# A change to a kernel

A Trainium2 kernel in Tile. Each change is traced through the code before it is run; then its result is given, and at the end why.

## The inputs

From the reference program:

~~~python
D_MODEL = 2048
BATCH = 1
SEQ = 256
DEPTH = 1
DEC_BATCH = 8
DEC_SEQ = 1
PAST_LEN = 1024
PAGE_SIZE = 128
N_HEADS = 16
N_KV_HEADS = 4
HEAD_DIM = 64
Q_PER_KV = N_HEADS // N_KV_HEADS
D_ATTN = N_HEADS * HEAD_DIM
D_KV = N_KV_HEADS * HEAD_DIM
WINDOW = 128
SSD_HEADS = 32
SSD_HEAD_DIM = 64
D_SSD = SSD_HEADS * SSD_HEAD_DIM
SSD_GROUPS = 4
HEADS_PER_GROUP = SSD_HEADS // SSD_GROUPS
D_STATE = 128
SSD_CONV = 4
SSD_CHUNK = 128
CONV_DIM = D_SSD + 2 * SSD_GROUPS * D_STATE
D_MIX = D_ATTN + D_SSD
IN_SPLITS = (D_ATTN, D_ATTN + D_KV, D_ATTN + 2 * D_KV, D_ATTN + 2 * D_KV + D_SSD,
             D_ATTN + 2 * D_KV + D_SSD + CONV_DIM)
D_IN = D_ATTN + 2 * D_KV + D_SSD + CONV_DIM + SSD_HEADS
N_MEM = 256
MEM_HEADS = 4
MEM_HEAD_DIM = 128
D_XATTN = MEM_HEADS * MEM_HEAD_DIM
D_FF = 11 * D_MODEL // 4
FFN_CONV = 3
EPS = 1e-6
kernel_name = 'hymba_swa_ssd_memxattn_convffn_step'
~~~

## The kernel

This version passes the check below. Parts that the changes do not touch are left out, as marked.

~~~python
from contextlib import ExitStack
import concourse.bass as bass
import concourse.tile as tile
from concourse import mybir
from concourse._compat import with_exitstack
F32 = mybir.dt.float32
F32R = mybir.dt.float32r
AF = mybir.ActivationFunctionType
ALU = mybir.AluOpType
AX = mybir.AxisListType
PSUM = bass.MemoryType.PSUM
D = 2048
KB = D // 128
TP, TS = 256, 8
T = TP + TS
EPS = 1e-6
DFF = 5632
FB = DFF // 128
NEG = -1e30
_PC = {}
def _cols():
    o = 0
    for name, n in (
        ("g_mix", KB), ("g_cross", KB), ("g_mem", KB), ("g_ffn", KB), ("g_ssd", KB), ("d_skip", KB),
        ("gq", 1), ("gk", 1), ("gcq", 1), ("gck", 1), ("sink_s", 1), ("sink_p", 16), ("a_bc", 32),
        ("cw", 4 * 24), ("cb", 24), ("fw", 3 * 88), ("fb", 88),
    ):
        _PC[name] = (o, o + n)
        o += n
    return o
NPC = _cols()
C_ID, C_ONE, C_BLK, C_TRI, C_HM, C_MASK, C_M4, C_SUM = 0, 128, 256, 384, 512, 640, 896, 900
NCST = 932
@with_exitstack
def hybrid_decoder_step_kernel(ctx: ExitStack, tc: tile.TileContext, I, O):
    nc = tc.nc
    V, S, P, PE = nc.vector, nc.scalar, nc.gpsimd, nc.tensor
    cpool = ctx.enter_context(tc.tile_pool(name="cpool", bufs=1))
    wpool = ctx.enter_context(tc.tile_pool(name="wpool", bufs=2))
    apool = ctx.enter_context(tc.tile_pool(name="apool", bufs=1))
    ps = ctx.enter_context(tc.tile_pool(name="ps", bufs=4, space=PSUM))
    banks = {"mm": 3, "s": 1, "t": 2, "x": 1, "y": 1}
    def psum(tag):
        return ps.tile([128, 512], F32, tag=tag, name=tag, bufs=banks[tag])
    def T3(pool, n, dt=F32, tag=None, name=None, bufs=None):
        return pool.tile([128, n, T], dt, tag=tag, name=name or tag, bufs=bufs)
    NPART, WBUFS = 1024, 4
    def raw_part(n=NPART):
        return wpool.tile([128, n], F32, tag="wraw", name="wraw", bufs=4)
    def weights(src, n=2048, into=None):
        out = []
        with tc.high_priority():
            for o in range(0, n, NPART):
# ... lines 54 to 58 left out
                else:
                    hi = wpool.tile([128, w], F32R, tag="whi", name="whi", bufs=WBUFS)
                    lo = wpool.tile([128, w], F32R, tag="wlo", name="wlo", bufs=WBUFS)
# ... lines 62 to 64 left out
        return out
    def split(hi, lo, x, g=None):
        if g is None:
            return S.copy(out=hi, in_=x), V.tensor_tensor(out=lo, in0=x, in1=hi.bitcast(F32), op=ALU.subtract)
        return (S.activation(out=hi, in_=x, func=AF.Copy, scale=g),
                V.scalar_tensor_tensor(out=lo, in0=x, scalar=g, in1=hi.bitcast(F32), op0=ALU.mult, op1=ALU.subtract))
    def mm3(out, wh, wl, xh, xl, start, stop):
        PE.matmul(out, wh, xh, start=start, stop=False)
        PE.matmul(out, wh, xl, start=False, stop=False)
        PE.matmul(out, wl, xh, start=False, stop=stop)
    def proj(units, acts, evac, n=T, nb=2, tag="mm"):
        outs = [psum(t) for t in (tag if isinstance(tag, list) else [tag] * nb)]
        for ui, (src, act) in enumerate(zip(units, acts)):
# ... lines 78 to 92 left out
    def quarters(name):
        return [T3(apool, 4, tag="R", name=f"{name}{i}", bufs=4) for i in range(4)]
    xT = quarters("xT")
    par = cpool.tile([128, NPC], F32, name="par")
    cst = cpool.tile([128, NCST], F32, name="cst")
    hcol = cpool.tile([32, 2], F32, name="hcol")
    wdt = T3(apool, 8, F32, "C", "wdt").rearrange("p a t -> p (a t)")[:, 0:512].rearrange("p (k c) -> p k c", c=32)
    w_in = I["w_in"]
    small = ctx.enter_context(tc.tile_pool(name="small", bufs=2))
    A = []
    for h in range(2):
        A.append((T3(apool, 8, F32R, "A", f"xh{h}", 4), T3(apool, 8, F32R, "A", f"xl{h}", 4)))
    def load_x(k, n):
        nc.sync.dma_start(out=xT[k // 4][:, k % 4:k % 4 + n, :], in_=I["xT"][:, k:k + n, :])
    def x_of(k):
        return xT[k // 4][:, k % 4, :], par[:, k:k + 1]
    def x_hi(k):
        x, g = x_of(k)
        return S.activation(out=A[k // 8][0][:, k % 8, :], in_=x, func=AF.Copy, scale=g)
    def x_lo(k):
        x, g = x_of(k)
        return V.scalar_tensor_tensor(out=A[k // 8][1][:, k % 8, :], in0=x, scalar=g, in1=A[k // 8][0][:, k % 8, :].bitcast(F32),
                                      op0=ALU.mult, op1=ALU.subtract)
    def unit_part(o=None):
        raw = raw_part()
        return (raw, *(wpool.tile([128, NPART], F32R, tag=t, name=t, bufs=WBUFS) for t in ("whi", "wlo")))
    pre = []
    def w_load(k, n, on=nc.sync):
        if k % 4 == 0:
            pre.append(unit_part())
        c = 256 * (k % 4)
        on.dma_start(out=pre[k // 4][0][:, c:c + 256 * n], in_=w_in[k // 8][:, 256 * (k % 8):256 * (k % 8 + n)])
    def w_piece(k, n):
        return (w[:, 256 * (k % 4):256 * (k % 4 + n)] for w in pre[k // 4])
    def w_hi(k, n):
        raw, hi, _ = w_piece(k, n)
        S.copy(out=hi, in_=raw)
    def w_lo(k, n):
        raw, hi, lo = w_piece(k, n)
        return V.tensor_tensor(out=lo, in0=raw, in1=hi.bitcast(F32), op=ALU.subtract)
    acc0 = small.tile([128, T], F32, tag="acc", bufs=1, name="acc0")
    table = small.tile([128, 1], F32, tag="r", bufs=2, name="table")
    dt_ps = psum("mm")
    first = [psum("t") for _ in range(2)]
    warm = psum("x")
    with tc.manual_schedule(engines={mybir.EngineType.SP, mybir.EngineType.PE, mybir.EngineType.Activation, mybir.EngineType.DVE}):
        V.memset(acc0, 0.0)
        load_x(0, 1)
        S.dma_start(out=par[:, 0:16], in_=I["par"][:, 0:16])
        w_load(0, 1, S)
        load_x(1, 1)
        w_load(1, 1, S)
        S.activation(out=table, in_=acc0[:, 0:1], func=AF.Copy)
        for _ in range(4):
            PE.matmul(warm[:, :T], acc0[:, 0:128], acc0, start=True, stop=True)
        for k in (2, 4, 6):
            load_x(k, 2)
            w_load(k, 2)
        for k in (0, 1):
            x_hi(k)
            raw, hi, _ = w_piece(k, 1)
            V.tensor_copy(out=hi, in_=raw)
            x_lo(k)
            w_lo(k, 1)
        for k in (2, 4, 6):
            x_hi(k)
            w_hi(k, 2)
            x_hi(k + 1)
            x_lo(k)
            w_lo(k, 2)
            x_lo(k + 1)
        w_load(8, 4)
# ... lines 165 to 170 left out
        for k in (8, 12):
            x_hi(k)
            w_hi(k, 4)
            for i in range(1, 4):
                x_hi(k + i)
            x_lo(k)
            w_lo(k, 4)
            for i in range(1, 4):
                x_lo(k + i)
        V.tensor_tensor(out=wdt, in0=wdt, in1=par[:, 0:16].unsqueeze(2).broadcast_to([128, KB, 32]), op=ALU.mult)
        for k in (16, 20):
            w_load(k, 4)
            w_hi(k, 4)
            wlast = w_lo(k, 4)
        nc.sync.dma_start(out=cst, in_=I["cst"])
        nc.sync.dma_start(out=par[:, 16:], in_=I["par"][:, 16:])
        nc.sync.dma_start(out=hcol, in_=I["hcol"])
        def first_k(k):
            wh, wl = (w.rearrange("p (k c) -> p k c", c=256)[:, k % 4, :] for w in pre[k // 4][1:])
            xh, xl = (a[:, k % 8, :] for a in A[k // 8])
            for i, (w, x) in enumerate(((wh, xh), (wh, xl), (wl, xh))):
                for m in range(2):
                    PE.matmul(first[m][:, :T], w[:, m * 128:(m + 1) * 128], x, start=k + i == 0, stop=k == KB - 1 and i == 2)
        def dt_round(r):
            for j in range(4):
                k = 4 * r + j
                PE.matmul(dt_ps[32 * j:32 * j + 32, :T], wdt[:, k, :], xT[k // 4][:, k % 4, :], start=r == 0, stop=r == 3)
        for k in range(KB):
            first_k(k)
# ... lines 200 to 202 left out
    def pc(name, i=0, n=1):
        o = _PC[name][0]
        return par[:, o + i:o + i + n]
    ident = cst[:, C_ID:C_ID + 128]
    ones = cst[:, C_ONE:C_ONE + 128]
    blk64 = cst[:, C_BLK:C_BLK + 128]
    tri = cst[:, C_TRI:C_TRI + 128]
    hm = cst[:, C_HM:C_HM + 128]
    maskb = cst[:, C_MASK:C_MASK + 256]
    eps = cpool.tile([128, 1], F32, name="eps")
    V.memset(eps, EPS)
    def tr(out, in_):
        k = in_.shape[0]
        PE.transpose(out, in_, cst[0:k, C_ID:C_ID + k])
    def rms(out, ss, n):
        S.activation(out=out, in_=ss, func=AF.Sqrt, bias=eps[0:out.shape[0]], scale=1.0 / n)
        V.reciprocal(out=out, in_=out)
    def sumsq(acc, x, first, w=T, on=P):
        if first:
            S.activation(out=acc, in_=x, func=AF.Square)
        else:
            sq = small.tile([128, T], F32, tag="sq", name="sq")
            S.activation(out=sq[:, :w], in_=x, func=AF.Square)
            on.tensor_tensor(out=acc, in0=acc, in1=sq[:, :w], op=ALU.add)
    def total(acc, n, name, w=T, pool=None):
        p = psum("y")
        PE.matmul(p[:, :w], ones, acc, start=True, stop=True)
        r = pool.tile([128, w], F32, name=name) if pool else small.tile([128, w], F32, tag="r", name=name, bufs=2)
        rms(r, p[:, :w], n)
        return r
    def col_rms(acc, name):
        p = psum("y")
        for c in range(2):
            PE.matmul(p[:, c:c + 1], acc[:, c * 128:c * 128 + 128], ones[:, 0:1], start=True, stop=True)
        t = cpool.tile([128, 2, 2], F32, name=name)
        rms(t[:, 0], p[:, 0:2], D)
        V.scalar_tensor_tensor(out=t[:, 1], in0=t[:, 0], scalar=1.0 / 128, in1=t[:, 0], op0=ALU.mult, op1=ALU.mult)
        return t
    cwh = pc("cw", 0, 120)
    V.tensor_scalar(out=cwh, in0=pc("cw", 0, 120), scalar1=0.5, scalar2=None, op0=ALU.mult)
    gq8 = cpool.tile([128, 1], F32, name="gq8")
    V.tensor_scalar(out=gq8, in0=pc("gq"), scalar1=0.125, scalar2=None, op0=ALU.mult)
    gssd = cpool.tile([128, KB], F32, name="gssd")
    V.tensor_scalar(out=gssd, in0=pc("g_ssd", 0, KB), scalar1=0.5, scalar2=None, op0=ALU.mult)
    gcq = cpool.tile([128, 1], F32, name="gcqs")
    V.tensor_scalar(out=gcq, in0=pc("gcq"), scalar1=128 ** -0.5, scalar2=None, op0=ALU.mult)
    sw = [T3(apool, 8, tag="B", name=f"sw{i}", bufs=4) for i in range(2)]
    with tc.issue_after(wlast.ins):
        for i in range(2):
            for j in range(2):
                S.activation(out=sw[i][:, 4 * j:4 * j + 4, :], in_=xT[2 * i + j], func=AF.Square)
            V.tensor_tensor(out=sw[i][:, 0:4, :], in0=sw[i][:, 0:4, :], in1=sw[i][:, 4:8, :], op=ALU.add)
    V.tensor_tensor(out=sw[0][:, 0:4, :], in0=sw[0][:, 0:4, :], in1=sw[1][:, 0:4, :], op=ALU.add)
    V.tensor_tensor(out=sw[0][:, 0:2, :], in0=sw[0][:, 0:2, :], in1=sw[0][:, 2:4, :], op=ALU.add)
    V.tensor_tensor(out=acc0, in0=sw[0][:, 0, :], in1=sw[0][:, 1, :], op=ALU.add)
    r0 = total(acc0, D, "r0")
    mix = ExitStack()
    mp = mix.enter_context(tc.tile_pool(name="mp", bufs=1))
    dram_la = tc.dram_tile([2, 32, 128], F32, name="dram_la")
    dram_ds = tc.dram_tile([32, 16], F32, name="dram_ds")
    dram_bc = tc.dram_tile([2, 32, 128], F32, name="dram_bc")
    t6 = apool.tile([32, 6, T], F32, tag="B", name="t6", bufs=4)
    t6n = iter(range(6))
    def t32(name):
        return t6[:, next(t6n), :]
    dtr = t32("dtr")
    with tc.high_priority():
        dt4 = small.tile([128, T], F32, tag="raw", name="dt4")
        V.tensor_tensor(out=dt4, in0=dt_ps[:, :T], in1=r0, op=ALU.mult)
    dt_sum = psum("x")
    PE.matmul(dt_sum[0:32, :T], cst[:, C_SUM:C_SUM + 32], dt4, start=True, stop=True)
    V.tensor_scalar(out=dtr, in0=dt_sum[0:32, :T], scalar1=hcol[:, 0:1], scalar2=None, op0=ALU.add)
    pair = [0]
    def in_pair(evac):
        i = pair[0]
        pair[0] += 1
        if i:
            proj([pre2 if i == 1 else w_in[2 * i], w_in[2 * i + 1]], A, evac, tag="t" if i > 13 and i % 2 else "mm")
        else:
            for m in range(2):
                with tc.high_priority():
                    evac(m, first[m][:, :T])
    cpast = apool.tile([128, 3, 24, 8], F32, tag="B", name="cpast", bufs=4)
    nc.sync.dma_start(out=cpast, in_=I["cpast"])
    kv = apool.tile([128, 2080], F32, tag="B", name="kv", bufs=4)
    kbd = kv[:, 0:1024].rearrange("p (a b c) -> p a b c", a=2, b=2)
    kn = kv[:, 1024:1552].rearrange("p (a t) -> p a t", a=2)
    vT = kv[:, 1552:2080].rearrange("p (a t) -> p a t", a=2)
    P.memset(kbd, 0.0)
    kcT = apool.tile([128, 16, 129], F32, tag="B", name="kcT", bufs=4)
    nc.sync.dma_start(out=kcT, in_=I["kcT"])
    vc = apool.tile([128, 16, 128], F32, tag="B", name="vc", bufs=4)
    nc.sync.dma_start(out=vc, in_=I["vc"])
    zz = apool.tile([128, 2, 4 * 136], F32, tag="B", name="zz", bufs=4)
    P.memset(zz, 0.0)
    zd = zz[:, :, 0:512].rearrange("p w (i c) -> p w i c", c=32)
    def zdiag(w, hs=slice(0, 128)):
        return zz[hs, w].rearrange("p (t x) -> p t x", x=136)[:, :, 0:128].rearrange("p t (j c) -> p t j c", c=32)
    qT = attn = T3(apool, 8, tag="C", name="attn")
    def headnorm(pm, r, gain, dst, red, n, w):
        raw = small.tile([128, T], F32, tag="raw", name="raw")
        with tc.high_priority():
            V.tensor_tensor(out=raw[:, :w], in0=pm, in1=r, op=ALU.mult)
        def side():
            sq = small.tile([128, T], F32, tag="sq", name="sq")
            S.activation(out=sq[:, :w], in_=raw[:, :w], func=AF.Square)
            p = psum("t")
            PE.matmul(p[:, :w], red, sq[:, :w], start=True, stop=True)
            rms(sq[:, :w], p[:, :w], n)
            V.scalar_tensor_tensor(out=dst, in0=raw[:, :w], scalar=gain, in1=sq[:, :w], op0=ALU.mult, op1=ALU.mult)
        return side
    def norm_pair(r, gain, dsts, red, n):
        sides = []
        in_pair(lambda m, pm: sides.append(headnorm(pm, r, gain, dsts[m], red, n, T)))
        for s in sides:
            s()
    norm_pair(r0, pc("gk"), [kn[:, m, :] for m in range(2)], blk64, 64)
    for pp in range(2):
        for h in range(2):
            hs = slice(64 * h, 64 * h + 64)
            S.activation(out=kbd[hs, pp, h, :], in_=kn[hs, pp, 0:TP], func=AF.Copy, scale=gq8[hs])
        V.tensor_copy(out=kcT[:, 8 * pp:8 * pp + 8, 128], in_=kn[:, pp, TP:T])
    nc.sync.dma_start(out=O["swa_k"], in_=kn[:, :, 128:256])
    nc.sync.dma_start(out=O["swa_ks"], in_=kcT)
    in_pair(lambda m, pm: V.tensor_tensor(out=vT[:, m, :], in0=pm, in1=r0, op=ALU.mult))
    nc.sync.dma_start(out=O["swa_v"], in_=vT[:, :, 128:])
    nc.sync.dma_start(out=O["swa_vs"], in_=vc)
    vn = mp.tile([128, 2, 2, 128], F32, name="vn")
    p = psum("y")
    for c in range(2):
        for pp in range(2):
            tr(p[:, (2 * c + pp) * 128:(2 * c + pp) * 128 + 128], vT[:, pp, c * 128:c * 128 + 128])
    S.copy(out=vn.rearrange("p a b c -> p (a b c)"), in_=p)
    ea = t32("ea")
    S.activation(out=ea, in_=dtr, func=AF.Abs)
    S.activation(out=ea, in_=ea, func=AF.Exp, scale=-1.0)
    s1 = t32("s1")
    V.tensor_scalar(out=s1, in0=ea, scalar1=2.0, scalar2=None, op0=ALU.add)
    V.reciprocal(out=s1, in_=s1)
    V.tensor_tensor(out=s1, in0=ea, in1=s1, op=ALU.mult)
    s2 = t32("s2")
    V.tensor_tensor(out=s2, in0=s1, in1=s1, op=ALU.mult)
    q = t32("q")
    V.tensor_scalar(out=q, in0=s2, scalar1=1.0 / 17, scalar2=None, op0=ALU.mult)
    for c in (15, 13, 11, 9, 7, 5, 3):
        V.scalar_tensor_tensor(out=q, in0=q, scalar=1.0 / c, in1=s2, op0=ALU.add, op1=ALU.mult)
    V.scalar_tensor_tensor(out=q, in0=q, scalar=1.0, in1=s1, op0=ALU.add, op1=ALU.mult)
    V.tensor_scalar(out=dtr, in0=dtr, scalar1=0.0, scalar2=None, op0=ALU.max)
    dtT = t32("dtT")
    V.scalar_tensor_tensor(out=dtT, in0=q, scalar=2.0, in1=dtr, op0=ALU.mult, op1=ALU.add)
    acol = mp.tile([32, 1], F32, name="acol")
    S.activation(out=acol, in_=hcol[:, 1:2], func=AF.Exp)
    V.tensor_scalar(out=acol, in0=acol, scalar1=-1.0, scalar2=None, op0=ALU.mult)
    abc = mp.tile([128, 32], F32, name="abc")
    S.activation(out=abc, in_=pc("a_bc", 0, 32), func=AF.Exp)
    V.tensor_scalar(out=abc, in0=abc, scalar1=-1.0, scalar2=None, op0=ALU.mult)
    dtn = mp.tile([128, 2, 32], F32, name="dtn")
    p = psum("x")
    for c in range(2):
        tr(p[:, c * 32:c * 32 + 32], dtT[:, c * 128:c * 128 + 128])
    V.tensor_copy(out=dtn, in_=p[:, :64].rearrange("p (c h) -> p c h", c=2))
    dtan = mp.tile([128, 2, 32], F32, name="dtan")
    V.tensor_tensor(out=dtan, in0=dtn, in1=abc.unsqueeze(1).broadcast_to([128, 2, 32]), op=ALU.mult)
    p = psum("x")
    dtan2 = dtan.rearrange("p c h -> p (c h)")
    PE.matmul(p[:, 0:64], tri, dtan2, start=True, stop=True)
    PE.matmul(p[:, 64:128], ones, dtan2, start=True, stop=True)
    for c in range(2):
        PE.matmul(p[0:32, 128 + c * 128:256 + c * 128], dtan[:, c, :], tri, start=True, stop=True)
    la = mp.tile([128, 64], F32, name="la")
    V.tensor_copy(out=la, in_=p[:, 0:64])
    de = mp.tile([128, 2, 32], F32, name="de")
    de2 = de.rearrange("p c h -> p (c h)")
    V.tensor_tensor(out=de2, in0=p[:, 64:128], in1=la, op=ALU.subtract)
    S.activation(out=de2, in_=de2, func=AF.Exp)
    V.tensor_tensor(out=de, in0=de, in1=dtn, op=ALU.mult)
    d1 = mp.tile([128, 32], F32, name="d1")
    S.activation(out=d1, in_=p[:, 96:128], func=AF.Exp)
    ring = []
    for i in range(3):
        u = mp.tile([128, 3 + T], F32, name=f"u{i}")
        P.memset(u[:, 0:3], 0.0)
        ring.append(u)
    ringn = [0]
    def next_u():
        ringn[0] += 1
        return ring[ringn[0] % 3]
    laT = next_u()[0:32, 3:259]
    V.tensor_copy(out=laT, in_=p[0:32, 128:384])
    nc.sync.dma_start(out=dram_la.rearrange("c h l -> h c l"), in_=laT.rearrange("p (c l) -> p c l", c=2))
    dsm = mp.tile([32, 2, 8], F32, name="dsm")
    V.tensor_copy(out=dsm[:, 0, :], in_=dtT[:, TP:T])
    S.activation(out=dsm[:, 1, :], in_=dtT[:, TP:T], func=AF.Exp, scale=acol)
    nc.sync.dma_start(out=dram_ds, in_=dsm.rearrange("p a b -> p (a b)"))
    ysam = mp.tile([128, KB, 8], F32, name="ysam")
    zsam = mp.tile([128, KB, 8], F32, name="zsam")
    dsb = cpool.tile([128, KB, 16], F32, name="dsb")
    xds = cpool.tile([128, KB, 8], F32, name="xds")
# ... lines 401 to 404 left out
    nsink = mp.tile([128, 16], F32, name="nsink")
    V.tensor_scalar(out=nsink, in0=pc("sink_p", 0, 16), scalar1=-1.0, scalar2=None, op0=ALU.mult)
    def attn_prompt(j, rq, nrq):
        pp = j // 4
        for c in range(2):
            nk = 128 * (c + 1)
            p = psum("s")
            s3 = p[:, 0:2 * nk].rearrange("p (h k) -> p h k", h=2)
            PE.matmul(s3, qT[:, j, c * 128:c * 128 + 128], kbd[:, pp, :, 0:nk], start=True, stop=True)
            e = mp.tile([128, 2, 256], F32, tag="h0", name="pe", bufs=3)
            ev = e[:, :, 0:nk]
            V.tensor_tensor(out=ev, in0=s3, in1=maskb[:, 256 - nk:256].unsqueeze(1).broadcast_to([128, 2, nk]), op=ALU.add)
            st = mp.tile([128, 8], F32, tag="st", name="st", bufs=4)
            mx, den, es = st[:, 0:2], st[:, 2:4], st[:, 4:6]
            V.tensor_reduce(out=mx, in_=ev, op=ALU.max, axis=AX.X)
            V.tensor_tensor(out=mx, in0=mx, in1=nrq[:, c, :], op=ALU.mult)
            V.tensor_tensor(out=mx, in0=mx, in1=nsink[:, 2 * j:2 * j + 2], op=ALU.min)
            V.tensor_tensor(out=es, in0=mx, in1=pc("sink_p", 2 * j, 2), op=ALU.add)
            S.activation(out=es, in_=es, func=AF.Exp)
            for h in range(2):
                S.activation(out=e[:, h, 0:nk], in_=e[:, h, 0:nk], func=AF.Exp, scale=rq[:, c, h:h + 1], bias=mx[:, h:h + 1],
                             accum_out=den[:, h:h + 1])
            V.tensor_tensor(out=den, in0=den, in1=es, op=ALU.add)
            V.reciprocal(out=den, in_=den)
            for h in range(2):
                V.tensor_scalar(out=e[:, h, 0:nk], in0=e[:, h, 0:nk], scalar1=den[:, h:h + 1], scalar2=None, op0=ALU.mult)
            p = psum("t")
            nb = c + 1
            for h in range(2):
                for kb in range(nb):
                    tr(p[:, (h * nb + kb) * 128:(h * nb + kb) * 128 + 128], e[:, h, kb * 128:kb * 128 + 128])
            pt = mp.tile([128, 4, 128], F32, tag="bc", name="pt", bufs=2)
            S.copy(out=pt[:, 0:2 * nb, :], in_=p[:, 0:2 * nk].rearrange("p (a q) -> p a q", q=128))
            o = psum("t")
            for h in range(2):
                for kb in range(nb):
                    PE.matmul(o[64 * h:64 * h + 64, 0:128], vn[:, kb, pp, 64 * h:64 * h + 64], pt[:, h * nb + kb, :],
                              start=kb == 0, stop=kb == nb - 1)
            marks["attn"] = S.copy(out=attn[:, j, c * 128:c * 128 + 128], in_=o[:, 0:128])
    marks = {}
    pq = psum("s")
    for jj in range(4):
        in_pair(lambda m, pm: V.tensor_tensor(out=qT[:, 2 * jj + m, :], in0=pm, in1=r0, op=ALU.mult))
        for j in (2 * jj, 2 * jj + 1):
            sq = small.tile([128, T], F32, tag="sq", name="sq")
            S.activation(out=sq[:, :TP], in_=qT[:, j, :TP], func=AF.Square)
            for c in range(2):
                PE.matmul(pq[:, 4 * j + 2 * c:4 * j + 2 * c + 2], sq[:, c * 128:c * 128 + 128], blk64[:, 0:128:64], start=True, stop=True)
    cpc = mp.tile([128, 24, 8], F32, name="cpc")
    ctmp = mp.tile([128, 2, TP], F32, tag="c", name="ctmp", bufs=2).rearrange("p a b -> p (a b)")[:, :192].rearrange("p (a b) -> p a b", b=8)
    def cwb(i):
        return cwh[:, i * 24:i * 24 + 24].unsqueeze(2).broadcast_to([128, 24, 8])
    V.tensor_tensor(out=cpc, in0=cpast[:, 0], in1=cwb(0), op=ALU.mult)
    for i in (1, 2):
        V.tensor_tensor(out=ctmp, in0=cpast[:, i], in1=cwb(i), op=ALU.mult)
        V.tensor_tensor(out=cpc, in0=cpc, in1=ctmp, op=ALU.add)
    V.tensor_tensor(out=cpc, in0=cpc, in1=cwb(4), op=ALU.add)
    rqs = mp.tile([128, 8, 2, 2], F32, name="rqs")
    rms(rqs.rearrange("p j c h -> p (j c h)"), pq[:, 0:32], 64)
    nrqs = mp.tile([128, 8, 2, 2], F32, name="nrqs")
    V.tensor_scalar(out=nrqs, in0=rqs, scalar1=-1.0, scalar2=None, op0=ALU.mult)
    for j in range(8):
        attn_prompt(j, rqs[:, j], nrqs[:, j])
    def attn_sample():
        qs = qT[:, :, TP:T]
        sq = mp.tile([128, 8, 8], F32, name="qs_sq")
        S.activation(out=sq, in_=qs, func=AF.Square)
        p = psum("t")
        PE.matmul(p[:, 0:64], blk64, sq.rearrange("p j b -> p (j b)"), start=True, stop=True)
        sq2 = sq.rearrange("p j b -> p (j b)")
        rms(sq2, p[:, 0:64], 64)
        V.scalar_tensor_tensor(out=sq, in0=qs, scalar=gq8, in1=sq, op0=ALU.mult, op1=ALU.mult)
        for h in range(2):
            hs = slice(64 * h, 64 * h + 64)
            for pp in range(2):
                V.tensor_copy(out=zdiag(0, hs)[:, 2 * pp:2 * pp + 2, :, 4 * h:4 * h + 4],
                              in_=sq[hs, 4 * pp:4 * pp + 4, :].rearrange("p g (q j) -> p q j g", j=4))
        p = psum("s")
        for t in range(4):
            for j in range(4):
                i = 4 * t + j
                PE.matmul(p[32 * j:32 * j + 32, 0:129], zd[:, 0, i, :], kcT[:, i, :], start=t == 0, stop=t == 3)
        sk = pc("sink_s")
        st = mp.tile([128, 8], F32, name="sts")
        mx, den, es = st[:, 0:1], st[:, 1:2], st[:, 2:3]
        V.tensor_reduce(out=mx, in_=p[:, 0:129], op=ALU.max, axis=AX.X)
        V.tensor_tensor(out=mx, in0=mx, in1=sk, op=ALU.max)
        V.tensor_scalar(out=mx, in0=mx, scalar1=-1.0, scalar2=None, op0=ALU.mult)
        S.activation(out=es, in_=sk, func=AF.Exp, bias=mx)
        e = mp.tile([128, 129], F32, tag="h0", name="es_e", bufs=3)
        S.activation(out=e, in_=p[:, 0:129], func=AF.Exp, bias=mx, accum_out=den)
        V.tensor_tensor(out=den, in0=den, in1=es, op=ALU.add)
        V.reciprocal(out=den, in_=den)
        V.tensor_scalar(out=e, in0=e, scalar1=den, scalar2=None, op0=ALU.mult)
        p = psum("t")
        tr(p[:, 0:128], e[:, 0:128])
        V.tensor_copy(out=zdiag(1)[:, :, :, 0:8], in_=p[:, 0:128].rearrange("p (j t c) -> p t j c", j=4, c=8))
        dg = mp.tile([128, 128], F32, tag="h0", name="dgs", bufs=3)
        V.tensor_scalar(out=dg, in0=ident, scalar1=e[:, 128:129], scalar2=None, op0=ALU.mult)
        o = psum("s")
        for t in range(4):
            for j in range(4):
                i = 4 * t + j
                PE.matmul(o[32 * j:32 * j + 32, 0:128], zd[:, 1, i, :], vc[:, i, :], start=t == 0, stop=t == 3)
        os_ = mp.tile([128, 128], F32, tag="bc", name="oss", bufs=2)
        S.copy(out=os_, in_=o[:, 0:128])
        o = psum("t")
        tr(o[:, 0:128], os_)
        PE.matmul(o[:, 128:256], hm, dg, start=True, stop=True)
        t = mp.tile([128, 2, 8, 8], F32, tag="bc", name="tso", bufs=2)
        for pp in range(2):
            V.tensor_tensor(out=t[:, pp].rearrange("p (q j) c -> p q j c", j=4),
                            in0=o[:, 128:256].rearrange("p (j a q c) -> p a q j c", j=4, a=2, q=2)[:, pp],
                            in1=vT[:, pp, TP:T].rearrange("p (q j) -> p q j", j=4).unsqueeze(3).broadcast_to([128, 2, 4, 8]), op=ALU.mult)
        t2 = t.rearrange("p a (q j) c -> p (a q) j c", j=4)
        V.tensor_tensor(out=t2, in0=t2, in1=o[:, 0:128].rearrange("p (j a c) -> p a j c", j=4, c=8), op=ALU.add)
        for pp in range(2):
            for h in range(2):
                hs = slice(64 * h, 64 * h + 64)
                V.tensor_copy(out=attn[hs, 4 * pp:4 * pp + 4, TP:T],
                              in_=t[hs, pp, :, 4 * h:4 * h + 4].rearrange("p b g -> p g b"))
    attn_sample()
    cnew = mp.tile([128, 24, 11], F32, name="cnew")
    def conv_blk(bi, pm):
        u = next_u()
        V.tensor_tensor(out=u[:, 3:], in0=pm, in1=r0, op=ALU.mult)
        return u
    def conv_side(b0, us, dst):
        c = mp.tile([128, 2, TP], F32, tag="c", name="c", bufs=2)
        for m, u in enumerate(us):
            bi = b0 + m
            V.tensor_copy(out=cnew[:, bi, :], in_=u[:, TP:])
            w = [cwh[:, i * 24 + bi:i * 24 + bi + 1] for i in range(4)]
            S.activation(out=c[:, m, :], in_=u[:, 0:TP], func=AF.Identity, scale=w[0], bias=cwh[:, 96 + bi:97 + bi])
            for i in range(1, 4):
                V.scalar_tensor_tensor(out=c[:, m, :], in0=u[:, i:i + TP], scalar=w[i], in1=c[:, m, :], op0=ALU.mult, op1=ALU.add)
        S.activation(out=dst, in_=c, func=AF.Tanh)
        V.scalar_tensor_tensor(out=dst, in0=dst, scalar=1.0, in1=c, op0=ALU.add, op1=ALU.mult)
    def conv_sample(b0, dst):
        c = mp.tile([128, 4, 8], F32, tag="csm", name="csm", bufs=1)
        V.tensor_tensor(out=c, in0=cnew[:, b0:b0 + 4, 3:11], in1=cwh[:, 72 + b0:76 + b0].unsqueeze(2).broadcast_to([128, 4, 8]), op=ALU.mult)
        V.tensor_tensor(out=c, in0=c, in1=cpc[:, b0:b0 + 4, :], op=ALU.add)
        th = mp.tile([128, 4, 8], F32, tag="tsm", name="tsm", bufs=1)
        S.activation(out=th, in_=c, func=AF.Tanh)
        V.scalar_tensor_tensor(out=dst, in0=th, scalar=1.0, in1=c, op0=ALU.add, op1=ALU.mult)
    BT = T3(mp, 4, tag="BT")
    CT = T3(mp, 4, tag="CT")
    def conv_pair(b0, dst):
        us = []
        in_pair(lambda m, pm: us.append(conv_blk(b0 + m, pm)))
        conv_side(b0, us, dst)
# ... lines 556 to 561 left out
    Bn = mp.tile([128, 2, 4, 128], F32, name="Bn")
# ... lines 563 to 566 left out
        S.copy(out=Bn[:, c, :, :], in_=p.rearrange("p (g n) -> p g n", g=4))
    for w, XT in enumerate((BT, CT)):
        p = psum("x")
        bcs = mp.tile([128, 32], F32, tag="bcs", name="bcs", bufs=2)
        V.tensor_copy(out=bcs.rearrange("p (g b) -> p g b", g=4), in_=XT[:, :, TP:T])
        tr(p[0:32, 0:128], bcs)
        bcr = mp.tile([32, 128], F32, tag="bcr", name="bcr", bufs=1)
        V.tensor_copy(out=bcr, in_=p[0:32, 0:128])
        nc.sync.dma_start(out=dram_bc[w], in_=bcr)
    xs = quarters("xs")
    def ssd_prompt(g):
        hs = slice(8 * g, 8 * g + 8)
        hp = mp.tile([128, 512], F32, tag="hp", name="hp", bufs=1)
        for c in range(2):
# ... lines 581 to 586 left out
            for hh in range(2):
                e = mp.tile([128, 4, 128], F32, tag="e", name="e", bufs=3)
# ... lines 589 to 599 left out
            xdt = mp.tile([128, 8, 64], F32, tag="xdt", name="xdt", bufs=2)
            V.tensor_tensor(out=xdt, in0=p.rearrange("p (h q) -> p h q", h=8),
                            in1=dtn[:, c, hs].unsqueeze(2).broadcast_to([128, 8, 64]), op=ALU.mult)
            xw = mp.tile([128, 8, 64], F32, tag="bc", name="xw", bufs=2)
# ... lines 604 to 613 left out
            if c == 1:
# ... lines 615 to 617 left out
                ti = mp.tile([128, 4, 128], F32, tag="bc", name="ti", bufs=2)
# ... lines 619 to 632 left out
    cbp = mp.tile([128, 32], F32, name="cbp")
    V.tensor_tensor(out=cbp.rearrange("p (g b) -> p g b", g=4), in0=BT[:, :, TP:T], in1=CT[:, :, TP:T], op=ALU.mult)
    p = psum("x")
    PE.matmul(p[:, 0:32], ones, cbp, start=True, stop=True)
    cbs = mp.tile([128, 4, 8], F32, name="cbs")
    V.tensor_copy(out=cbs.rearrange("p g b -> p (g b)"), in_=p[:, 0:32])
    ych = mp.tile([128, KB, 8], F32, name="ych")
    def ssd_sample(g):
        for q in range(2):
            rows = slice(4 * q, 4 * q + 4)
            cb = mp.tile([128, 4, 128], F32, tag="cb", name="cb", bufs=1)
            nc.gpsimd.dma_start(out=cb, in_=dram_bc[1][8 * g + 4 * q:8 * g + 4 * q + 4, :].partition_broadcast(128))
            for i in range(4):
                h0 = mp.tile([128, 4, 128], F32, tag="h0", name="h0", bufs=3)
                nc.gpsimd.dma_start(out=h0, in_=I["h0"][4 * g + i][:, rows, :])
                V.tensor_tensor(out=h0, in0=h0, in1=cb, op=ALU.mult)
                V.tensor_reduce(out=ych[:, 4 * g + i, rows], in_=h0, op=ALU.add, axis=AX.X)
    def conv_group(g):
        for i in (0, 2):
            conv_pair(4 * g + i, xs[g][:, i:i + 2, :TP])
        gs = slice(4 * g, 4 * g + 4)
        x = ysam[:, gs, :]
        conv_sample(4 * g, x)
        V.tensor_tensor(out=xds[:, gs, :], in0=x, in1=dsb[:, gs, 0:8], op=ALU.mult)
        V.tensor_tensor(out=x, in0=x, in1=pc("d_skip", 4 * g, 4).unsqueeze(2).broadcast_to([128, 4, 8]), op=ALU.mult)
    Y = [(T3(apool, 8, F32R, "B", f"yh{h}", 4), T3(apool, 8, F32R, "B", f"yl{h}", 4)) for h in range(2)]
    accy = small.tile([128, T], F32, tag="acc", bufs=1, name="accy")
    def z_pair(i):
        zs = []
        def ev(m, pm):
            z = next_u()[:, 3:]
            V.tensor_tensor(out=z, in0=pm, in1=r0, op=ALU.mult)
            V.tensor_copy(out=zsam[:, 2 * i + m, :], in_=z[:, TP:])
            zs.append(z[:, :TP])
        in_pair(ev)
        for m in range(2):
# ... lines 669 to 671 left out
            th = small.tile([128, T], F32, tag="raw", name="th")[:, :TP]
# ... lines 673 to 677 left out
    def gate_sample():
        t = mp.tile([128, 2, TP], F32, tag="c", name="ts1", bufs=2).rearrange("p a b -> p (a b)")[:, :8 * KB].rearrange("p (k b) -> p k b", b=8)
        V.tensor_tensor(out=ych, in0=ych, in1=dsb[:, :, 8:16], op=ALU.mult)
        V.tensor_tensor(out=ysam, in0=ysam, in1=ych, op=ALU.add)
        V.tensor_tensor(out=t.rearrange("p (g i) b -> p g i b", g=4), in0=xds.rearrange("p (g i) b -> p g i b", g=4),
                        in1=cbs.unsqueeze(2).broadcast_to([128, 4, 4, 8]), op=ALU.mult)
        V.tensor_tensor(out=ysam, in0=ysam, in1=t, op=ALU.add)
        V.tensor_tensor(out=ysam, in0=ysam, in1=zsam, op=ALU.mult)
        S.activation(out=zsam, in_=zsam, func=AF.Tanh, scale=0.5)
        V.scalar_tensor_tensor(out=ysam, in0=zsam, scalar=1.0, in1=ysam, op0=ALU.add, op1=ALU.mult)
        V.tensor_tensor(out=t, in0=ysam, in1=ysam, op=ALU.mult)
        V.tensor_reduce(out=accy[:, TP:], in_=t.rearrange("p k b -> p b k"), op=ALU.add, axis=AX.X)
        V.tensor_tensor(out=ysam, in0=ysam, in1=gssd.unsqueeze(2).broadcast_to([128, KB, 8]), op=ALU.mult)
# ... lines 691 to 693 left out
    def res_load():
        r = T3(apool, 4, tag="R", name=f"res{len(res)}", bufs=4)
        nc.sync.dma_start(out=r, in_=I["xT"][:, 4 * len(res):4 * len(res) + 4, :])
        res.append(r)
# ... lines 698 to 717 left out
    AT = (T3(apool, 8, F32R, "A", "ath", 4), T3(apool, 8, F32R, "A", "atl", 4))
# ... lines 719 to 723 left out
        def ev(m, pm, i=i):
            k = 2 * i + m
            x = res[k // 4][:, k % 4, :]
            V.tensor_tensor(out=x, in0=pm, in1=x, op=ALU.add)
# ... lines 728 to 735 left out
    xp = cr.enter_context(tc.tile_pool(name="xp", bufs=1))
    mraw = []
    for h in range(4):
        mr = xp.tile([128, 4, TP], F32, tag="mr", name="mraw", bufs=5)
        nc.sync.dma_start(out=mr, in_=I["memT"][:, 4 * h:4 * h + 4, :])
        mraw.append(mr)
    mh = [T3(apool, 8, F32R, "C", "mh0"), xp.tile([128, 8, TP], F32R, name="mh1")]
    ml = []
    accm = xp.tile([128, 512], F32, tag="e", name="accm", bufs=2)[:, :TP]
    def wide(name):
        return xp.tile([128, 4 * T], F32, tag="kt", name=name, bufs=4)
    sl = [wide("msq")[:, 0:4 * TP].rearrange("p (k t) -> p k t", k=4) for _ in range(3)]
    def fold(acc, w):
        V.tensor_tensor(out=w[:, 0:2, :], in0=w[:, 0:2, :], in1=w[:, 2:4, :], op=ALU.add)
        V.tensor_tensor(out=acc, in0=w[:, 0, :], in1=w[:, 1, :], op=ALU.add)
    def memory_sum(h):
        S.activation(out=sl[h % 3], in_=mraw[h], func=AF.Square)
        if h:
            V.tensor_tensor(out=sl[1], in0=sl[1], in1=sl[2 if h == 2 else 0], op=ALU.add)
        if h == 3:
            fold(accm, sl[1])
    sx = wide("xsq").rearrange("p (k t) -> p k t", k=4)
    def x1_sum(c):
        w = sx if c == 0 else wide("xsq").rearrange("p (k t) -> p k t", k=4)
        S.activation(out=w, in_=res[c], func=AF.Square)
        if c:
            V.tensor_tensor(out=sx, in0=sx, in1=w, op=ALU.add)
        if c == 3:
            fold(accx, sx)
    def memory_parts(k):
        if k % 4 == 0:
            ml.append(xp.tile([128, 4, TP], F32R, tag="mr", name="ml", bufs=5))
        split(*mem_hl(k), mraw[k // 4][:, k % 4, :], pc("g_mem", k))
    def mem_hl(k):
        return mh[k // 8][:, k % 8, :TP], ml[k // 4][:, k % 4, :]
    X1 = [(T3(apool, 8, F32R, "A", f"x1h{h}", 4), T3(apool, 8, F32R, "A", f"x1l{h}", 4)) for h in range(2)]
    accx = small.tile([128, T], F32, tag="acc", bufs=1, name="accx")
    for i in range(8):
        def ev(m, pm, i=i):
            k = 2 * i + m
            x = res[k // 4][:, k % 4, :]
            t = small.tile([128, T], F32, tag="raw", name="raw")
            V.tensor_tensor(out=t, in0=pm, in1=ry, op=ALU.mult)
            V.tensor_tensor(out=x, in0=t, in1=x, op=ALU.add)
            marks["x1"] = split(X1[k // 8][0][:, k % 8, :], X1[k // 8][1][:, k % 8, :], x, pc("g_cross", k))
# ... lines 781 to 792 left out
    def flat(name):
        return T3(apool, 8, tag="B", name=name, bufs=4).rearrange("p a t -> p (a t)")
# ... lines 795 to 799 left out
    qsp = xp.tile([128, 4, 32], F32, name="qsp")
    qq = xp.tile([128, 4, 32], F32, name="qq")
    qz = pp1[:, 1024:2056]
    pz = xp.tile([128, 2, 8, 32], F32, name="pz")
    for t in (qsp, qq, qz, pz):
        V.memset(t, 0.0)
    def head_rms(sqs, rc):
        p = psum("y")
        t = xp.tile([128, 2, 2], F32, tag="hr", name="hr", bufs=4)
        for c in range(2):
            for m in range(2):
                PE.matmul(p[:, 2 * c + m:2 * c + m + 1], sqs[m][:, c * 128:c * 128 + 128], ones[:, 0:1], start=True, stop=True)
            S.activation(out=t[:, c, :], in_=p[:, 2 * c:2 * c + 2], func=AF.Sqrt, bias=eps, scale=rc[:, 1, c:c + 1])
        V.reciprocal(out=t, in_=t)
        return t
    def q_pair(i):
        sqs = []
        def ev(m, pm):
            S.activation(out=qx[:, 2 * i + m, :], in_=pm[:, :TP], func=AF.Copy, scale=gcq)
            S.activation(out=qsp[:, 2 * i + m, 0:8], in_=pm[:, TP:], func=AF.Copy, scale=gcq)
            sq = small.tile([128, T], F32, tag="sq", name="sq")
            S.activation(out=sq, in_=pm, func=AF.Square)
            sqs.append(sq)
        proj([I["w_cq"][2 * i], I["w_cq"][2 * i + 1]], X1, ev)
        ms = slice(2 * i, 2 * i + 2)
        V.tensor_copy(out=qz.rearrange("p (b x) -> p b x", x=129)[:, :, 64 * i:64 * i + 64:32], in_=qsp[:, ms, 0:8].rearrange("p m b -> p b m"))
# ... lines 826 to 828 left out
        V.tensor_tensor(out=t, in0=t, in1=r1c[:, 0].unsqueeze(2).broadcast_to([128, 2, 2]), op=ALU.mult)
        return t
    def k_pair(i):
        sqs, raws = [], []
        def ev(m, pm):
            raw = small.tile([128, T], F32, tag="raw", name="raw")
            S.activation(out=raw[:, :TP], in_=pm, func=AF.Copy, scale=pc("gck"))
            raws.append(raw)
            sq = small.tile([128, T], F32, tag="sq", name="sq")
            S.activation(out=sq[:, :TP], in_=pm, func=AF.Square)
            sqs.append(sq)
        proj([I["w_ck"][2 * i], I["w_ck"][2 * i + 1]], [mem_hl, mem_hl], ev, n=TP)
        f = head_rms(sqs, rmc)
        for m in range(2):
            p = psum("t")
            for c in range(2):
                dg = xp.tile([128, 128], F32, tag="dg", name="dg", bufs=2)
# ... lines 846 to 848 left out
    def sample_probs():
# ... lines 850 to 858 left out
        st = xp.tile([128, 4], F32, name="sst")
# ... lines 860 to 865 left out
        e = xp.tile([128, 512], F32, tag="e", name="es", bufs=2)[:, 0:256]
# ... lines 867 to 876 left out
    def sample_out():
# ... lines 878 to 883 left out
        rs = xp.tile([128, 128], F32, tag="dg", name="rs", bufs=2)
# ... lines 885 to 894 left out
    def probs(h, f):
# ... lines 896 to 899 left out
        st = xp.tile([128, 4], F32, tag="st", name="st", bufs=4)
# ... lines 901 to 903 left out
        e = xp.tile([128, 512], F32, tag="e", name="e", bufs=2)
# ... lines 905 to 929 left out
    def out_head(h):
        pt = pts[h // 2][:, h % 2]
        o = psum("s" if h % 2 else "y")
        for kb in range(2):
            PE.matmul(o[:, 0:256], vx[:, kb, h * 128:h * 128 + 128], pt[:, kb, :], start=kb == 0, stop=kb == 1)
        S.copy(out=OH[:, h, :TP], in_=o[:, 0:256])
        V.tensor_tensor(out=OL[:, h, :TP], in0=o[:, 0:256], in1=OH[:, h, :TP].bitcast(F32), op=ALU.subtract)
    k_pair(0)
    r1c = col_rms(accx, "r1c")
    ax4 = xp.tile([128, 4, 32], F32, name="ax4")
# ... lines 940 to 943 left out
    r1s = cpool.tile([128, 2], F32, name="r1s")
# ... lines 945 to 953 left out
    OHL = T3(apool, 8, F32R, "A", "ohl", 4)
    OH, OL = OHL[:, 0:4, :], OHL[:, 4:8, :]
# ... lines 956 to 973 left out
    accx2 = small.tile([128, T], F32, tag="acc", bufs=1, name="accx2")
    def x2_ev(k, pm):
        x = res[k // 4][:, k % 4, :]
        V.tensor_tensor(out=x, in0=pm, in1=x, op=ALU.add)
        split(X2[k // 8][0][:, k % 8, :], X2[k // 8][1][:, k % 8, :], x, pc("g_ffn", k))
# ... lines 979 to 1003 left out
    fp = ctx.enter_context(tc.tile_pool(name="fp", bufs=1))
    fpast = fp.tile([128, 2, 88, 8], F32, name="fpast")
    nc.sync.dma_start(out=fpast, in_=I["fpast"])
    fnew = fp.tile([128, 88, 10], F32, name="fnew")
    fpc = fp.tile([128, 88, 8], F32, name="fpc")
    ftmp = fp.tile([128, 88, 8], F32, name="ftmp")
    bbs = {}
    hns = {}
    def new_state(k, q):
        g = k // 4
        if q == 0:
            if k % 4 == 0:
                bbs[g] = fp.tile([128, 8, 128], F32, tag="bb", name="bb", bufs=2)
                nc.sync.dma_start(out=bbs[g], in_=dram_bc[0][8 * g:8 * g + 8, :].partition_broadcast(128))
            hns[k] = fp.tile([128, 8, 128], F32, tag="hs", name="hn", bufs=3)
# ... lines 1019 to 1026 left out
    def past():
        def wb(i):
            return pc("fw", i * 88, 88).unsqueeze(2).broadcast_to([128, 88, 8])
        P.tensor_tensor(out=fpc, in0=fpast[:, 0], in1=wb(0), op=ALU.mult)
        P.tensor_tensor(out=ftmp, in0=fpast[:, 1], in1=wb(1), op=ALU.mult)
        P.tensor_tensor(out=fpc, in0=fpc, in1=ftmp, op=ALU.add)
        P.tensor_tensor(out=fpc, in0=fpc, in1=pc("fb", 0, 88).unsqueeze(2).broadcast_to([128, 88, 8]), op=ALU.add)
# ... lines 1034 to 1036 left out
    def up(g):
        H = (T3(apool, 8, F32R, "A", f"hh{g}", 4), T3(apool, 8, F32R, "A", f"hl{g}", 4))
        n = len(groups[g])
        for ii, i in enumerate(groups[g]):
            us = []
            def ev(m, pm, i=i):
                bi = i + FB * m
                u = fp.tile([128, 2 + T], F32, tag="u", name="u", bufs=4)
                P.memset(u[:, 0:2], 0.0)
                ffn["ev"] = V.tensor_tensor(out=u[:, 2:], in0=pm, in1=r2, op=ALU.mult)
                us.append(u)
# ... lines 1048 to 1051 left out
            for m in range(2):
# ... lines 1053 to 1055 left out
                c = fp.tile([128, TP], F32, tag="c", name="c", bufs=4)
# ... lines 1057 to 1069 left out
        for m in range(2):
            bi = b0 + FB * m
            t = fp.tile([128, 8, 8], F32, tag="sc", name="sc", bufs=4)[:, 0:n, :]
# ... lines 1073 to 1085 left out
            def ev(m, pm, b0=b0):
                k = b0 + m
                x = res[k // 4][:, k % 4, :]
                V.tensor_tensor(out=x, in0=pm, in1=x, op=ALU.add)
                if last:
                    nc.sync.dma_start(out=O["y"][:, k, :], in_=x)
# ... lines 1092 to 1101 left out
_OUTS = [
# ... lines 1103 to 1125 left out
    def feat(a):
        return f(a.T.reshape(-1, 128, a.shape[0]).transpose(1, 0, 2))
    def units(w, kb, c):
        k, n = w.shape
        u = w.reshape(k // (128 * kb), kb, 128, n // c, c).transpose(3, 0, 2, 1, 4)
        return f(u.reshape(n // c * (k // (128 * kb)), 128, kb * c))
    def col(a):
        return a.reshape(-1, 128).T
# ... lines 1134 to 1185 left out
    def tok(a):
        return f(a.transpose(2, 1, 0).reshape(a.shape[2], -1))
# ... lines 1188 to 1209 left out
def build(shapes):
    import concourse.bacc as bacc
    nc = bacc.Bacc("TRN2", target_bir_lowering=False, num_devices=1)
    ins = {n: nc.dram_tensor(f"in_{n}_dram", s, dt, kind="ExternalInput").ap() for n, (s, dt) in shapes.items()}
    outs = {n: nc.dram_tensor(f"out_{n}_dram", s, F32, kind="ExternalOutput").ap() for n, s in _OUTS}
    with tile.TileContext(nc, schedule_with_timeline_sim=True) as tc:
        hybrid_decoder_step_kernel(tc, ins, outs)
    return nc
def kernel(**inputs):
    import numpy as np
    from concourse.bass_utils import run_bass_kernel_spmd
    arrays = _pack(np, inputs)
    nc = build({n: (a.shape, mybir.dt.from_np(a.dtype)) for n, a in arrays.items()})
    r = run_bass_kernel_spmd(nc, [{f"in_{n}_dram": a for n, a in arrays.items()}], core_ids=[0])
    return _unpack(np, {n: r.results[0][f"out_{n}_dram"] for n, _ in _OUTS})
~~~

## The check

Each version is built for the chip and then run in the instruction-level simulator with its race detector on. The run must end, and the outputs must be finite and agree with the reference within bounds. A version can fail by a data race, a semaphore race, a deadlock, NaN or inf, wrong values, a read of memory that it has not written, or a refusal by the build. The simulator fills memory that was never written with NaN and refuses most reads of bytes that still belong to an earlier tile. Tile gives a tile its slot at its first write; tiles of one tag take their slots in the order in which the code first writes them, while other ready work may be reordered; a deadlock over slots is found when the kernel is built. The race detector takes semaphore waits and drains, with what follows from them, as order. Queue order serves between TensorE's matmuls and transposes, except in the row-tile case below; on another engine it does not order a compute instruction's write after an earlier compute instruction's read, whatever the distance. It also counts as data races, when nothing orders them, two engines on one PSUM bank and 32-partition quadrant, reads included; two matmuls from different row tiles of one tiling mode into one bank and quadrant; and two Pool instructions in which different Q7 cores both read or both write the same 16 partitions, the cores being counted from each operand's start partition. A wait on an engine's compute instruction covers its earlier compute instructions. Most reads of SBUF or PSUM bytes last written under another tensor's name are refused, padding included.

## Change 1, to the kernel above

~~~diff
--- before.py
+++ after.py
@@ -126,13 +126,13 @@
         return (w[:, 256 * (k % 4):256 * (k % 4 + n)] for w in pre[k // 4])
     def w_hi(k, n):
         raw, hi, _ = w_piece(k, n)
-        S.copy(out=hi, in_=raw)
+        return S.copy(out=hi, in_=raw)
     def w_lo(k, n):
         raw, hi, lo = w_piece(k, n)
         return V.tensor_tensor(out=lo, in0=raw, in1=hi.bitcast(F32), op=ALU.subtract)
     acc0 = small.tile([128, T], F32, tag="acc", bufs=1, name="acc0")
     table = small.tile([128, 1], F32, tag="r", bufs=2, name="table")
-    dt_ps = psum("mm")
+    dt_ps = psum("s")
     first = [psum("t") for _ in range(2)]
     warm = psum("x")
     with tc.manual_schedule(engines={mybir.EngineType.SP, mybir.EngineType.PE, mybir.EngineType.Activation, mybir.EngineType.DVE}):
@@ -180,8 +180,7 @@
         V.tensor_tensor(out=wdt, in0=wdt, in1=par[:, 0:16].unsqueeze(2).broadcast_to([128, KB, 32]), op=ALU.mult)
         for k in (16, 20):
             w_load(k, 4)
-            w_hi(k, 4)
-            wlast = w_lo(k, 4)
+            wlast = w_hi(k, 4), w_lo(k, 4)
         nc.sync.dma_start(out=cst, in_=I["cst"])
         nc.sync.dma_start(out=par[:, 16:], in_=I["par"][:, 16:])
         nc.sync.dma_start(out=hcol, in_=I["hcol"])
@@ -213,7 +212,7 @@
     V.memset(eps, EPS)
     def tr(out, in_):
         k = in_.shape[0]
-        PE.transpose(out, in_, cst[0:k, C_ID:C_ID + k])
+        return PE.transpose(out, in_, cst[0:k, C_ID:C_ID + k])
     def rms(out, ss, n):
         S.activation(out=out, in_=ss, func=AF.Sqrt, bias=eps[0:out.shape[0]], scale=1.0 / n)
         V.reciprocal(out=out, in_=out)
@@ -247,7 +246,7 @@
     gcq = cpool.tile([128, 1], F32, name="gcqs")
     V.tensor_scalar(out=gcq, in0=pc("gcq"), scalar1=128 ** -0.5, scalar2=None, op0=ALU.mult)
     sw = [T3(apool, 8, tag="B", name=f"sw{i}", bufs=4) for i in range(2)]
-    with tc.issue_after(wlast.ins):
+    with tc.issue_after(wlast[0].ins), tc.issue_after(wlast[1].ins):
         for i in range(2):
             for j in range(2):
                 S.activation(out=sw[i][:, 4 * j:4 * j + 4, :], in_=xT[2 * i + j], func=AF.Square)
@@ -255,23 +254,23 @@
     V.tensor_tensor(out=sw[0][:, 0:4, :], in0=sw[0][:, 0:4, :], in1=sw[1][:, 0:4, :], op=ALU.add)
     V.tensor_tensor(out=sw[0][:, 0:2, :], in0=sw[0][:, 0:2, :], in1=sw[0][:, 2:4, :], op=ALU.add)
     V.tensor_tensor(out=acc0, in0=sw[0][:, 0, :], in1=sw[0][:, 1, :], op=ALU.add)
-    r0 = total(acc0, D, "r0")
+    S.activation(out=table, in_=sw[1][:, 7, 0:1], func=AF.Sqrt)
+    with tc.high_priority():
+        r0 = total(acc0, D, "r0")
     mix = ExitStack()
     mp = mix.enter_context(tc.tile_pool(name="mp", bufs=1))
     dram_la = tc.dram_tile([2, 32, 128], F32, name="dram_la")
     dram_ds = tc.dram_tile([32, 16], F32, name="dram_ds")
     dram_bc = tc.dram_tile([2, 32, 128], F32, name="dram_bc")
-    t6 = apool.tile([32, 6, T], F32, tag="B", name="t6", bufs=4)
+    t8 = apool.tile([128, 8, T], F32, tag="B", name="t8", bufs=4)
+    t6 = t8[0:32]
     t6n = iter(range(6))
     def t32(name):
         return t6[:, next(t6n), :]
     dtr = t32("dtr")
     with tc.high_priority():
-        dt4 = small.tile([128, T], F32, tag="raw", name="dt4")
+        dt4 = t8[:, 6, :]
         V.tensor_tensor(out=dt4, in0=dt_ps[:, :T], in1=r0, op=ALU.mult)
-    dt_sum = psum("x")
-    PE.matmul(dt_sum[0:32, :T], cst[:, C_SUM:C_SUM + 32], dt4, start=True, stop=True)
-    V.tensor_scalar(out=dtr, in0=dt_sum[0:32, :T], scalar1=hcol[:, 0:1], scalar2=None, op0=ALU.add)
     pair = [0]
     def in_pair(evac):
         i = pair[0]
@@ -331,8 +330,12 @@
     p = psum("y")
     for c in range(2):
         for pp in range(2):
-            tr(p[:, (2 * c + pp) * 128:(2 * c + pp) * 128 + 128], vT[:, pp, c * 128:c * 128 + 128])
+            vtr = tr(p[:, (2 * c + pp) * 128:(2 * c + pp) * 128 + 128], vT[:, pp, c * 128:c * 128 + 128])
     S.copy(out=vn.rearrange("p a b c -> p (a b c)"), in_=p)
+    dt_sum = psum("x")
+    with tc.issue_after(vtr.ins):
+        PE.matmul(dt_sum[0:32, :T], cst[:, C_SUM:C_SUM + 32], dt4, start=True, stop=True)
+    V.tensor_scalar(out=dtr, in0=dt_sum[0:32, :T], scalar1=hcol[:, 0:1], scalar2=None, op0=ALU.add)
     ea = t32("ea")
     S.activation(out=ea, in_=dtr, func=AF.Abs)
     S.activation(out=ea, in_=ea, func=AF.Exp, scale=-1.0)
@@ -379,14 +382,14 @@
     d1 = mp.tile([128, 32], F32, name="d1")
     S.activation(out=d1, in_=p[:, 96:128], func=AF.Exp)
     ring = []
-    for i in range(3):
+    for i in range(4):
         u = mp.tile([128, 3 + T], F32, name=f"u{i}")
         P.memset(u[:, 0:3], 0.0)
         ring.append(u)
     ringn = [0]
     def next_u():
         ringn[0] += 1
-        return ring[ringn[0] % 3]
+        return ring[ringn[0] % 4]
     laT = next_u()[0:32, 3:259]
     V.tensor_copy(out=laT, in_=p[0:32, 128:384])
     nc.sync.dma_start(out=dram_la.rearrange("c h l -> h c l"), in_=laT.rearrange("p (c l) -> p c l", c=2))
@@ -442,14 +445,19 @@
                               start=kb == 0, stop=kb == nb - 1)
             marks["attn"] = S.copy(out=attn[:, j, c * 128:c * 128 + 128], in_=o[:, 0:128])
     marks = {}
-    pq = psum("s")
+    qsq = [T3(apool, 4, tag="R", name=f"qsq{i}", bufs=4) for i in range(2)]
+    nw = zz[:, :, 512:544]
+    for d in range(2):
+        for h in range(2):
+            P.memset(nw[64 * h:64 * h + 64, d, 2 * d + h:2 * d + h + 1], 1.0)
     for jj in range(4):
         in_pair(lambda m, pm: V.tensor_tensor(out=qT[:, 2 * jj + m, :], in0=pm, in1=r0, op=ALU.mult))
         for j in (2 * jj, 2 * jj + 1):
-            sq = small.tile([128, T], F32, tag="sq", name="sq")
-            S.activation(out=sq[:, :TP], in_=qT[:, j, :TP], func=AF.Square)
-            for c in range(2):
-                PE.matmul(pq[:, 4 * j + 2 * c:4 * j + 2 * c + 2], sq[:, c * 128:c * 128 + 128], blk64[:, 0:128:64], start=True, stop=True)
+            S.activation(out=qsq[j // 4][:, j % 4, :TP], in_=qT[:, j, :TP], func=AF.Square)
+    pq = psum("s")
+    for d in range(2):
+        for j in range(4):
+            PE.matmul(pq[32 * j:32 * j + 32, 0:TP], nw[:, d, :], qsq[d][:, j, :TP], start=d == 0, stop=d == 1)
     cpc = mp.tile([128, 24, 8], F32, name="cpc")
     ctmp = mp.tile([128, 2, TP], F32, tag="c", name="ctmp", bufs=2).rearrange("p a b -> p (a b)")[:, :192].rearrange("p (a b) -> p a b", b=8)
     def cwb(i):
@@ -459,12 +467,19 @@
         V.tensor_tensor(out=ctmp, in0=cpast[:, i], in1=cwb(i), op=ALU.mult)
         V.tensor_tensor(out=cpc, in0=cpc, in1=ctmp, op=ALU.add)
     V.tensor_tensor(out=cpc, in0=cpc, in1=cwb(4), op=ALU.add)
-    rqs = mp.tile([128, 8, 2, 2], F32, name="rqs")
-    rms(rqs.rearrange("p j c h -> p (j c h)"), pq[:, 0:32], 64)
-    nrqs = mp.tile([128, 8, 2, 2], F32, name="nrqs")
+    qn = small.tile([128, T], F32, tag="raw", name="qn")[:, :TP]
+    V.tensor_copy(out=qn, in_=pq[:, 0:TP])
+    pq = psum("x")
+    for c in range(2):
+        tr(pq[:, c * 128:c * 128 + 128], qn[:, c * 128:c * 128 + 128])
+    rqs = mp.tile([128, 2, 4, 4], F32, name="rqs")
+    S.activation(out=rqs, in_=pq[:, 0:256].rearrange("p (c j x) -> p c j x", c=2, j=4)[:, :, :, 0:4], func=AF.Sqrt, bias=eps, scale=1.0 / 64)
+    V.reciprocal(out=rqs, in_=rqs)
+    nrqs = mp.tile([128, 2, 4, 4], F32, name="nrqs")
     V.tensor_scalar(out=nrqs, in0=rqs, scalar1=-1.0, scalar2=None, op0=ALU.mult)
     for j in range(8):
-        attn_prompt(j, rqs[:, j], nrqs[:, j])
+        d = 2 * (j // 4)
+        attn_prompt(j, rqs[:, :, j % 4, d:d + 2], nrqs[:, :, j % 4, d:d + 2])
     def attn_sample():
         qs = qT[:, :, TP:T]
         sq = mp.tile([128, 8, 8], F32, name="qs_sq")
~~~

### Trace

1. The diff in order.
 - `w_hi` returns its instruction.
 - `dt_ps` moves from tag "mm" to "s".
 - `wlast` becomes a pair; `tr` returns its instruction; two nested `issue_after` blocks.
 - A Sqrt into `table` reads `sw[1][:, 7, 0:1]`; `total(acc0)` gets high priority.
 - `t6` becomes `t8[0:32]` of a [128, 8, T] tile, tag "B"; `dt4` is `t8[:, 6, :]`.
 - The `dt_sum` matmul moves behind `vtr`.
 - The ring grows from 3 to 4.
 - Two `qsq` tiles, tag "R"; `nw` in `zz[:, :, 512:544]` with four Pool memsets; `pq` is now four quadrants of 256 columns.
 - `qn`, two transposes into "x", `rqs`/`nrqs` as [128, 2, 4, 4], and new indices to `attn_prompt`.

2. `wlast = w_hi(k, 4), w_lo(k, 4)` builds a tuple of an Activation and a DVE instruction. Squares follow the first, adds follow the second. Both lie inside the manual schedule before the block, so the edges point backwards only.

3. Does `dt_ps` in "s" block another user? "s" has one bank. The next taker is the new `pq = psum("s")`, written after all four query pairs. `dt_ps` is last read by the `dt4` multiply, which needs `r0`, from `total` on "y". Nothing there waits on "s". The calls of `dt_round` are partly left out; its four column quadrants fit one bank as before.

4. `table` was first written in the manual block, so it keeps its place as first "r" tile; `r0` takes the second slot. The Sqrt input is `sw[1]` row 7, written by the j=1 square (rows 4 to 7) and only read by the add. It is a square, so the root is finite.

5. Size of `t8`: 8 x 264 x 4 = 8448 bytes, equal to `sw0` in the same tag, so tag "B" does not grow. The names take six rows: dtr, ea, s1, s2, q, dtT are 0 to 5. `dt4` is row 6, all 128 partitions written by the multiply before the K=128 matmul reads them. Row 7 has no reader. The [0:32] view gives the same partitions as before.

6. `dt_sum` after `vtr`: `vtr` needs `vT` and bank "y", which `total` frees. `vT` needs `r0` and an "mm" bank. None needs `dtr`. "x" goes warm, `dt_sum`, `dtn`, the decay group, then later `pq`, in code order. No loop appears.

7. Could slots of "B" deadlock, now that `pq` needs `zz`? The order is sw0, sw1, t8, cpast, kv, kcT, vc, zz over four slots. kv and kcT follow the two `sw` tiles. vc and zz need `t8` and `cpast` released. `t8` ends with the `dsm` reads. `cpast` ends with the `cpc` operations, which stand after the `pq` matmuls in the code. Those DVE operations read only `cpast`, `cwh`, `ctmp` and `cpc`; `ctmp` is the first "c" tile. They are ready work that may go ahead, so zz gets its slot and `pq` follows. The cycle does not close.

8. "R" slots: xT0 to xT3, then qsq0 and qsq1, then four `xs`. The `xT` readers (splits, dt rounds, squares) all precede. `qsq` is released by the `pq` matmuls; `xs` waits at most for that. `attn_prompt` does not need `xs`. Only `:TP` of each `qsq` row is written and read.

9. Does zdiag touch `nw`? Its written positions are 136t + 32j + c with c at most 7. First: 0; middle, t=2, j=1, c=7: 311; last, t=3, j=3, c=7: 511. `nw` starts at 512 and ends at 543, inside 544. `P.memset(zz, 0.0)` fills all of it under the same name, so unset `nw` entries are zero.

10. Values: for d=0 the ones are in columns 0 and 1, for d=1 in 2 and 3, each over one 64-partition half. `pq[32j+2d+h]` receives the squares of head tile 4d+j, half h; the other d adds zero. `start=d == 0` clears only the written quadrant of the bank, since the Trainium skill's PSUM page states the zero region per bank and quadrant. Thus j=1 starting does not disturb j=0. The row tile is full height throughout and the width is 256 fp32 columns.

11. `qn` copies all 128 rows, all written because each weight has 32 columns. After transposing, column c*128+32j+x holds x=2d+h. `rqs[:, :, j % 4, d:d+2]`: j=0 gives j'=0, x 0:2; j=5 gives j'=1, x 2:4; j=7 gives j'=3, x 2:4. Then `rq[:, c, h:h+1]` is right. Shapes [128, 2, 4, 4] agree on both sides, and `eps` keeps the root positive.

12. Bank "s": the next "s" writer, `attn_prompt`, waits for the `qn` copy. The transposes go to "x", read by Activation only.

13. Pool: `P.memset(zz, 0.0)` starts at partition 0, so core 4 writes 64 to 79. `P.memset(nw[64:128, ...])` starts at 64, so core 0 writes 64 to 79. This is two different cores writing the same bytes. The skill's GPSIMD page says consecutive Pool instructions are no barrier between cores and asks for a semaphore wait. Is there one? The two overlap in one tile, so the framework records a write-after-write dependency; it generates the semaphores for tracked dependencies. The h=0 memsets keep the core mapping. A wait elided within one engine, with nothing else ordering the two memsets, would be a race; nothing printed shows that elision.

14. Ring of four: the fourth tile adds 267 x 4 = 1068 bytes; its columns 0:3 are zeroed. `laT` uses ring[1]. Modulus and length agree. Reuse distance only grows.

15. Weighing: slots, banks, indices and first writes close. The riskiest new access is the Pool memset at start partition 64 over the zeroed `zz`, closed by the tracked overlap in one tile. A pass is forecast, with a data race at that memset as the main alternative.

Verdict before the run: it passes the check (chance of passing: 69 in 100).

### Result

The version passed the check. It also gave the right result on a Trainium2 chip.

## Why change 1 passed

A near version deadlocked:

~~~text
DeadlockException: Deadlock detected!
Tile t6_335 (needed by I-498, InstTensorScalarPtr from kernel.py::336) is waiting for a slot of tag 'B' of pool 'apool' (bufs=4); all of that tag's slots are held by kcT_342, kv_340, vc_344, zz_346.
Tile s_1209 (needed by I-1210, InstMatmult from kernel.py::414) is waiting for a slot of tag 's' (without tag= or offset=, a tile's tag is its name) of pool 'ps' (bufs=1); all of that tag's slots are held by s_1180.
Tile pe_1182 (needed by I-1183, InstTensorTensor from kernel.py::417) is waiting for a slot of tag 'h0' of pool 'mp' (bufs=3); all of that tag's slots are held by pe_1103, pe_1128, pe_1157.
[cut]
~~~

From that version to this one (the hunks that bear on the fault; 2 others are left out):

~~~diff
--- before.py
+++ after.py
@@ -263,5 +263,6 @@
     dram_ds = tc.dram_tile([32, 16], F32, name="dram_ds")
     dram_bc = tc.dram_tile([2, 32, 128], F32, name="dram_bc")
-    t6 = apool.tile([32, 6, T], F32, tag="B", name="t6", bufs=4)
+    t8 = apool.tile([128, 8, T], F32, tag="B", name="t8", bufs=4)
+    t6 = t8[0:32]
     t6n = iter(range(6))
     def t32(name):
@@ -269,5 +270,5 @@
     dtr = t32("dtr")
     with tc.high_priority():
-        dt4 = apool.tile([128, T], F32, tag="R", name="dt4", bufs=4)
+        dt4 = t8[:, 6, :]
         V.tensor_tensor(out=dt4, in0=dt_ps[:, :T], in1=r0, op=ALU.mult)
     pair = [0]
@@ -330,8 +331,9 @@
     for c in range(2):
         for pp in range(2):
-            tr(p[:, (2 * c + pp) * 128:(2 * c + pp) * 128 + 128], vT[:, pp, c * 128:c * 128 + 128])
+            vtr = tr(p[:, (2 * c + pp) * 128:(2 * c + pp) * 128 + 128], vT[:, pp, c * 128:c * 128 + 128])
     S.copy(out=vn.rearrange("p a b c -> p (a b c)"), in_=p)
     dt_sum = psum("x")
-    PE.matmul(dt_sum[0:32, :T], cst[:, C_SUM:C_SUM + 32], dt4, start=True, stop=True)
+    with tc.issue_after(vtr.ins):
+        PE.matmul(dt_sum[0:32, :T], cst[:, C_SUM:C_SUM + 32], dt4, start=True, stop=True)
     V.tensor_scalar(out=dtr, in0=dt_sum[0:32, :T], scalar1=hcol[:, 0:1], scalar2=None, op0=ALU.add)
     ea = t32("ea")
~~~

The easiest break was slot order in tag "B", since the change moves the `dtr` write behind `vtr`. Tile gives a slot at the first write (the check's rule), so `t8` must be written before the tiles that outlive it hold every "B" slot. `dt4 = t8[:, 6, :]` does that: the early multiply `V.tensor_tensor(out=dt4, in0=dt_ps[:, :T], in1=r0, op=ALU.mult)` is now the first write of `t8`. The order is sw0, sw1, t8, cpast, kv, kcT, vc, zz. `vc` and `zz` then wait for `t8` and `cpast`, whose last printed readers need neither.

In the near version `dt4` was its own tile in tag "R". The first write of `t6` was therefore the late `V.tensor_scalar(out=dtr, ...)`, which stands at line 336 by the last hunk's numbering, the line the message gives for I-498, behind the writes of `kv`, `kcT`, `vc` and `zz`. The message says exactly this: `t6_335`, needed by I-498, waits while those four hold every "B" slot. `kcT`, `vc` and `zz` are released only by `attn_sample`, which follows `attn_prompt`; the message shows `pe_1182` and `s_1209` stuck there. The middle of the cycle is cut, so the exact link from `dtr` to them is only likely. The near version found its deadlock at build, so nothing of it reached a chip.

The trace in hindsight. The forecast was right. Step 7 decided it: it counts `t8` third in tag "B", ahead of `kv`, `kcT`, `vc` and `zz`, and follows both releases. It leaves unsaid that this place rests on the `dt4` write that step 5 puts in row 6. Recounted: 8448 bytes, 311, 511, 1068 bytes and the `rqs` indices all hold. Step 13 rested partly on a guess, "nothing printed shows that elision"; the pass settles it for the checker, and the chip run gave the right result without proving the order there. Step 3 names left-out `dt_round` calls. Steps 7 and 8 also take the unseen lines to add no reader.

To carry over. When a change delays the write that first touched a tile in a shared tag, recount the tag's slots in first-write order and check that an earlier write still claims the slot before longer-lived tiles fill it.
